# A change to a kernel

A Trainium2 kernel in raw Bass. Each change is traced through the code before it is run; then its result is given, and at the end why.

## The inputs

From the reference program:

~~~python
D_MODEL = 1024
BATCH = 1
SEQ = 512
DEPTH = 1
DEC_BATCH = 1
DEC_SEQ = 256
PAST_LEN = 128
MIX_W = D_MODEL
ATT_W = MIX_W // 2
ATT_HEADS = 4
ATT_V_DIM = ATT_W // ATT_HEADS
ATT_QK_DIM = ATT_V_DIM // 2
ROT_DIM = ATT_QK_DIM // 4
ROPE_THETA = 500000.0
Q_BLOCK = 128
M_W = MIX_W - ATT_W
M_HEADS = 4
M_HEAD_DIM = M_W // M_HEADS
M_CHUNK = 128
CONV_K = 5
N_GATES = 4 * M_HEADS
SPLITS = (ATT_W, ATT_W, ATT_W, M_W, M_W, M_W, M_W, N_GATES)
PROJ_W = sum(SPLITS)
SPLIT_AT = tuple(sum(SPLITS[:j + 1]) for j in range(len(SPLITS) - 1))
PEER_HEADS = 8
PEER_QDIM = 256
PEER_HALF = PEER_QDIM // 2
N_KEYS = 128
N_EXPERTS = N_KEYS * N_KEYS
PEER_TOPK = 16
PEER_BLOCK = 128
PLE_DIM = 256
EPS = 1e-6
kernel_name = "hymba_diffattn_mlstm_peer_encoder"
_drawn_inputs = setup_inputs
def setup_inputs(seed: int = 0) -> dict:
    key = jax.random.key(seed)
    ks = jax.random.split(key, 24)
    f32 = jnp.float32
    nrm = lambda k, shape, scale: jax.random.normal(k, shape, f32) * scale
    gain = lambda k, shape: 1.0 + 0.02 * jax.random.normal(k, shape, f32)
    f_bias = jnp.linspace(3.0, 6.0, M_HEADS, dtype=f32)
    zb = jnp.zeros((M_HEADS,), f32)
    gate_off = jnp.stack([zb, f_bias, zb, f_bias])
    gate_bias = (0.1 * jax.random.normal(ks[6], (DEPTH, 4, M_HEADS), f32) + gate_off).reshape(DEPTH, N_GATES)
    return {
        "x_prompt": nrm(ks[0], (BATCH, SEQ, D_MODEL), 1.0),
        "x_sample": nrm(ks[1], (DEC_BATCH, DEC_SEQ, D_MODEL), 1.0),
        "p_prompt": nrm(ks[2], (DEPTH, BATCH, SEQ, PLE_DIM), 1.0),
        "p_sample": nrm(ks[3], (DEPTH, DEC_BATCH, DEC_SEQ, PLE_DIM), 1.0),
        "norm_mix": gain(ks[4], (DEPTH, D_MODEL)),
        "w_in": nrm(ks[5], (DEPTH, D_MODEL, PROJ_W), D_MODEL ** -0.5),
        "gate_bias": gate_bias,
        "conv_qk": nrm(ks[7], (DEPTH, CONV_K, 2 * M_W), CONV_K ** -0.5),
        "lambda_qk": nrm(ks[8], (DEPTH, 4, ATT_QK_DIM), 0.1),
        "attn_gain": gain(ks[9], (DEPTH, ATT_V_DIM)),
        "mlstm_gain": gain(ks[10], (DEPTH, M_W)),
        "w_out": nrm(ks[11], (DEPTH, MIX_W, D_MODEL), MIX_W ** -0.5),
        "norm_ffn": gain(ks[12], (DEPTH, D_MODEL)),
        "peer_wq": nrm(ks[13], (DEPTH, D_MODEL, PEER_HEADS * PEER_QDIM), D_MODEL ** -0.5),
        "peer_subkeys": nrm(ks[14], (DEPTH, PEER_HEADS, 2, N_KEYS, PEER_HALF), PEER_HALF ** -0.5),
        "peer_u": nrm(ks[15], (DEPTH, N_EXPERTS, D_MODEL), D_MODEL ** -0.5),
        "peer_v": nrm(ks[16], (DEPTH, N_EXPERTS, D_MODEL), PEER_HEADS ** -0.5),
        "norm_ple": gain(ks[17], (DEPTH, D_MODEL)),
        "ple_w_gate": nrm(ks[18], (DEPTH, D_MODEL, D_MODEL), D_MODEL ** -0.5),
        "ple_w_proj": nrm(ks[19], (DEPTH, PLE_DIM, D_MODEL), PLE_DIM ** -0.5),
        "norm_final": gain(ks[20], (D_MODEL,)),
    }
def setup_inputs(seed=0):
    import zlib
    import numpy as np
    out = dict(_drawn_inputs(seed))
    spreads = {}
    factors = {'attn_gain': 9.719,
     'mlstm_gain': 8.529,
     'norm_ffn': 9.068,
     'norm_ple': 64.0,
     'norm_final': 8.674}
    for name, (base, spread) in spreads.items():
        noise = np.random.default_rng([zlib.crc32(name.encode()), seed]).standard_normal(out[name].shape)
        drawn = base * np.exp(spread * noise) if base else spread * noise
        out[name] = __import__('jax').numpy.asarray(drawn.astype(out[name].dtype))
    for name, factor in factors.items():
        out[name] = (out[name] * factor).astype(out[name].dtype)
    return out
~~~

## The kernel

This version passes the check below. Parts that the changes do not touch are left out, as marked.

~~~python
from contextlib import ExitStack
import concourse.bass as bass
from concourse import mybir
ALU = mybir.AluOpType
ACT = mybir.ActivationFunctionType
AX = mybir.AxisListType
F32 = mybir.dt.float32
U32 = mybir.dt.uint32
BF16 = mybir.dt.bfloat16
P = 128
D = 1024
DC = D // P
NT = 6
TOK = NT * P
H = 4
HALF = 8
QK = 64
PH = 8
K16 = 16
NSLOT = PH * K16
# ... lines 21 to 24 left out
NK = 128
NGATE = 16
FIRST_TILE = {"B": 4, "A": 0}
TILES = {"B": 2, "A": 4}
ORDER = ("B", "A")
SEQS = [(0, 4), (4, 2)]
ND = 4
DTOK = ND * P
TU = 8
# ... lines 34 to 38 left out
NS = 2
# ... lines 40 to 56 left out
def mix0(s):
    return 2 * H + 2 * TILES[s]
def proj_end(s, i):
    return (4, 8)[i] if i < 2 else 2 * H + (i - 1) * TILES[s]
def mlstm_slots(s):
    nt = TILES[s]
    steps = [("bc", 0, 0)] + [("weights", 0, j) for j in range(nt)]
    for h in range(H):
        if h + 1 < H:
            steps.append(("bc", h + 1, 0))
        steps += [("out", h, t) for t in range(nt)]
        if h + 1 < H:
            steps += [("weights", h + 1, j) for j in range(nt)]
    n = 3 * nt
    return [steps[len(steps) * i // n:len(steps) * (i + 1) // n] for i in range(n)]
def choice_steps(i):
# ... lines 73 to 103 stand in the diff
    last, uses, out = [-1] * 6, [0] * 6, []
    for r in range(2 * NS * NSLOT):
        b = min(range(3 if r < early else 6 if r < wide else 4), key=lambda n: last[n])
        uses[b] += 1
        out.append((b, last[b] + 1, uses[b]))
        last[b] = r
    return out
FIRST = 14
TILE_SLOTS = 27
def unit_slot(u):
    t, j = divmod(u, P // TU)
    return FIRST + TILE_SLOTS * t + TILE_SLOTS * j // (P // TU)
def plan_up(dots):
    at = [[] for _ in range(NK + 1)]
    sparse = dots[:]
    row = [("row", r // P, r % P) for r in range(NS * NSLOT)]
# ... lines 120 to 125 stand in the diff
    for t in range(ND):
        search = choice_steps(3 + t) if t + 1 < ND else []
        n0 = FIRST + TILE_SLOTS * t
        at[n0] += [("tables", t, 0)]
        for i in range(TILE_SLOTS):
            if search:
                at[n0 + i] += take(search, 1 + (i % 4 == 0))
            if t + 1 == ND:
                at[n0 + i] += take(sparse, 2)
            else:
                at[n0 + i] += take(sparse, 1 + (i % 6 == 5))
        if t + 1 < ND:
            at[n0 + TILE_SLOTS - 1] += [("scale", 3 + t, 0)]
    for n in range(FIRST + ND * TILE_SLOTS, NK - 1):
        at[n] += take(sparse, 3)
# ... lines 141 to 147 stand in the diff
TAIL_SHARE = (5, 5, 5, 5, 5, 4, 2, 0)
TAIL_ROWS = sum(TAIL_SHARE)
LAST_ROWS = LEFT[len(LEFT) - TAIL_ROWS:]
TAIL_PLAN = [take(LAST_ROWS, n) for n in TAIL_SHARE]
LEFT = LEFT[:len(LEFT) - TAIL_ROWS]
DOWN_PLAN = [LEFT[len(LEFT) * n // (NK - 2):len(LEFT) * (n + 1) // (NK - 2)] for n in range(NK - 2)] + [[], []]
def hymba_layer(nc, x_a, x_b, pT_a, pT_b, norm_mix, w_in, gate_w, gate_b, conv_w, lambda_qk, attn_gain,
# ... lines 155 to 157 left out
    with ctx:
        def sb(name, shape, dt=F32):
            return ctx.enter_context(nc.sbuf_tensor(name, shape, dt))
# ... lines 161 to 164 left out
        def view(at, *dims):
# ... lines 166 to 168 left out
            assert at + n <= WORDS, (at, dims)
            v = arena[:, at:at + n]
# ... lines 171 to 182 left out
        X_AT, HT_AT, W_AT = 0, NT * D, NT * D + 4096
# ... lines 184 to 203 left out
        pre, aT, mT, att, vm, mo, av, ws = {}, {}, {}, {}, {}, {}, {}, {}
# ... lines 205 to 220 left out
        junk_sq = wbc[:, 0:P]
# ... lines 222 to 247 left out
        oh = arena[:, HT_AT:HT_AT + 4096].bitcast(BF16).rearrange(
# ... lines 249 to 272 left out
        def tiny(*dims, dt=F32):
            n = 1
            for d in dims:
                n *= d
            v = small[:, spos[0]:spos[0] + n]
            spos[0] += n
            assert spos[0] <= 1024
            if dt != F32:
                v = v.bitcast(dt)
            if len(dims) == 2:
                v = v.rearrange("p (a b) -> p a b", a=dims[0])
            elif len(dims) == 3:
                v = v.rearrange("p (a b c) -> p a b c", a=dims[0], b=dims[1])
            return v
        ident = sb("ident", [P, P])
        gw = sb("gw", [P, 2, DC, 2, 36], BF16)
        gb = tiny(2)
        convw = tiny(2 * H, 5)
        again = tiny(1)
        again08 = tiny(1)
        mgain = tiny(H)
        ropet = tiny(4, 2, HALF)
        ssq = tiny(NT)
        var = tiny(NT)
        rstd = tiny(NT)
        lsum = tiny(2)
        lexp = tiny(2)
        nlam = tiny(1)
        acol = tiny(NT, 36)
        floor = tiny(NT, 36)
        den = tiny(2)
        rden = tiny(2)
        hsum = tiny(2, P)
        mss = tiny(NT * H)
        ass_ = tiny(NT * H)
        mrs = tiny(NT * H)
# ... lines 309 to 315 stand in the diff
        kp = [0]
        def peer_tiny(*dims, dt=F32):
            n = 1
            for d in dims:
                n *= d
            v = pk[:, kp[0]:kp[0] + n]
            kp[0] += n
            assert kp[0] <= PK
            if dt != F32:
                v = v.bitcast(dt)
            if len(dims) == 2:
                v = v.rearrange("p (a b) -> p a b", a=dims[0])
            elif len(dims) == 3:
                v = v.rearrange("p (a b c) -> p a b c", a=dims[0], b=dims[1])
            return v
        topv = peer_tiny(PH, 2, K16)
        topi = peer_tiny(PH, 2, K16, dt=U32)
        topb = peer_tiny(PH * 2 * K16).bitcast(BF16).rearrange("p (h a r u) -> p h a r u", h=PH, a=2, u=2)
        bestv = peer_tiny(PH, K16)
        bestc = peer_tiny(PH, K16, dt=U32)
        rank_u = peer_tiny(NSLOT, dt=U32)
        rank = peer_tiny(NSLOT)
        e1 = peer_tiny(NSLOT)
        e2 = peer_tiny(NSLOT)
        gate = peer_tiny(NSLOT)
        eT = peer_tiny(P).bitcast(BF16).rearrange("p (a n) -> p a n", a=2)
        gT = peer_tiny(P).bitcast(BF16).rearrange("p (a n) -> p a n", a=2)
        iota_f = peer_tiny(NK)
        iota_pairs = peer_tiny(NK).bitcast(BF16).rearrange("p (n u) -> p n u", u=2)
        idx = peer_tiny(NS, NSLOT, dt=U32)
        gate_of = peer_tiny(NS, NSLOT)
        dots = peer_tiny(NS, NSLOT)
        coef = peer_tiny(NS, NSLOT)
        rank_b = peer_tiny(NSLOT // 2).bitcast(BF16)
        iota16_pairs = peer_tiny(K16).bitcast(BF16).rearrange("p (r u) -> p r u", u=2)
        gsum = peer_tiny(PH)
        iota16 = peer_tiny(K16)
        ps = ctx.enter_context(nc.psum_tensor("ps", [P, 8, 512], F32))
# ... lines 354 to 362 left out
        MIXER = ("gates_done", "gates_copied", "proj_done", "proj_copied", "rope_done", "qk_trans", "qk_copied",
                 "conv_done", "silu_done", "gate_abs", "gate_exp", "gate_ln", "rows_done", "cols_trans", "cols_done",
                 "bc_done", "w_exp", "w_mask", "s_done", "ws_ready", "num_done", "num_used", "mem_squared",
                 "sc_done", "nm_done", "prob_exp", "comb_done", "ctr_done", "combT_done", "att_mm", "att_done",
# ... lines 367 to 379 left out
        dots_done, coef_gelu, coef_done = sem("dots_done"), sem("coef_gelu"), sem("coef_done")
# ... lines 381 to 383 left out
        tab_trans, tab_done = sem("tab_trans"), sem("tab_done")
        oh_step, oh_ready = sem("oh_step"), sem("oh_ready")
# ... lines 386 to 433 left out
        def _(sp):
# ... lines 435 to 471 left out
            sp.dma_start(lq, lambda_qk.rearrange("(o a) b -> o a b", o=1).to_broadcast([P, 4, QK])).then_inc(lam_ready, 16)
            for s in ORDER:
# ... lines 474 to 494 left out
                sp.wait_ge(Q[s]["att_done"], nt * H)
# ... lines 496 to 544 left out
            sp.wait_ge(u_split, NK)
# ... lines 546 to 549 left out
            for i in range(2):
                sp.wait_ge(ga_out[i], 16 * NK // 2)
# ... lines 552 to 558 left out
            sp.wait_ge(act_done, NK)
# ... lines 560 to 571 left out
        def _(pool):
# ... lines 573 to 582 left out
            g.tensor_copy(iota_pairs, iota_f.unsqueeze(2).to_broadcast([P, NK, 2])).then_inc(mk, 1)
            g.tensor_copy(iota16_pairs, iota16.unsqueeze(2).to_broadcast([P, K16, 2])).then_inc(mk, 1)
# ... lines 585 to 640 left out
            pool.wait_ge(Q["A"]["num_done"], H * TILES["A"])
# ... lines 642 to 658 left out
        def _(pe):
# ... lines 660 to 792 left out
            def attend(s):
# ... lines 794 to 810 left out
                def values(m):
                    h, t = divmod(m, nt)
                    pe.wait_ge(q["combT_done"], ONCE["combT_done"] * (s == "A") + m + 1)
                    if m >= 2:
                        pe.wait_ge(q["att_done"], m - 1)
# ... lines 816 to 829 left out
            def mix_out(s):
                q, nt = Q[s], TILES[s]
                def turn_heads(t):
                    pe.wait_ge(q["cnorm"], ONCE["cnorm"] * (s == "A") + 2 * (t + 1))
                    if t == 1:
                        pe.wait_ge(q["att_done"], nt * H)
# ... lines 836 to 906 left out
            def up(n):
                pe.wait_ge(u_split, n + 1)
                if n >= 2:
                    pe.wait_ge(gelu_done, n - 1)
                for c in range(DC):
                    for w, x in ((uh, xh), (uh, xl), (ul, xh)):
                        mm = nc.tensor.matmul(ps[:, n % 2, :], w[n % 4][:, c, :], x[:, c, :],
                                              start=(c == 0 and w is uh and x is xh),
                                              stop=(c == DC - 1 and w is ul))
                mm.then_inc(up_done, 1)
            def gate_matrices(u):
                pe.wait_ge(oh_ready, 3 * u + 3)
                if u >= 2:
                    pe.wait_ge(g_evac, u - 1)
                for i in range(TU):
                    for part in range(2):
                        mm = nc.tensor.matmul(ps[:, 2 + 2 * (u % 2) + i // 4, (i % 4) * P:(i % 4 + 1) * P],
                                              oh[:, u % 2, 0, i // 2, :, i % 2], oh[:, u % 2, 2 + part, i // 2, :, i % 2],
                                              start=(part == 0), stop=(part == 1))
                mm.then_inc(g_mm, 1)
            def turn_tables(t):
# ... lines 928 to 931 left out
            units = 0
            for n in range(NK):
# ... lines 934 to 936 left out
                while units < UNITS and unit_slot(units) < n:
                    gate_matrices(units)
                    units += 1
            assert units == UNITS
            pe.wait_ge(gelu_done, NK)
            pe.wait_ge(g_evac, UNITS)
            pe.wait_ge(tab_done, 3 * ND)
            for n in range(NK):
# ... lines 945 to 970 left out
        def _(act):
            a = nc.scalar
            def norm(k, tiles, scratch, loaded=0, ready=None):
# ... lines 974 to 977 left out
                for i, t in enumerate(tiles):
# ... lines 979 to 984 left out
                    a.activation(scratch, X[:, t], ACT.Square, accum_out=ssq[:, t:t + 1]).then_inc(N["ssq"], 1)
# ... lines 986 to 988 left out
            def norm_halves(k, n, into):
                for i in range(2 * n):
                    t, half = i // 2, i % 2
                    act.wait_ge(N["trans"], norms_before(k, "trans") + i + 1)
                    a.activation(into[:, 0, 4 * half:4 * half + 4, t * P:(t + 1) * P],
                                 ps[:, half, :].rearrange("p (c n) -> p c n", c=4), ACT.Copy).then_inc(N["hi"], 1)
            def cast_w(n):
# ... lines 996 to 1002 left out
                for part in range(2):
                    b = 2 * n + part
                    act.wait_ge(raw_ready[b % 3], 16 * (b // 3 + 1))
                    if out_proj:
                        for c in range(4):
                            ins = a.activation(Ws[n % 2][:, 0, 4 * part + c], raw[b % 3][:, c], ACT.Copy,
                                               scale=again08 if part == 0 else mgain[:, c:c + 1])
# ... lines 1010 to 1012 left out
            def norm_copies(k, n, into, first=0):
                for i in range(2 * n):
                    t, half = first + i // 2, i % 2
                    act.wait_ge(N["trans"], norms_before(k, "trans") + i + 1)
                    a.activation(into[:, 4 * half:4 * half + 4, t * P:(t + 1) * P],
                                 ps[:, half, :].rearrange("p (c n) -> p c n", c=4), ACT.Copy).then_inc(N["hT"], 1)
            def take_projection(s, i, grp):
                q, nt = Q[s], TILES[s]
                name = BLOCKS[i][0]
                for f in range(4 if name in ("mq", "mk") else nt):
                    act.wait_ge(q["proj_done"], grp + 1)
                    src = ps[:, 2 + grp % 4, :]
                    if name in ("mq", "mk"):
                        c = f + (4 if name == "mk" else 0)
                        a.activation(pre[s][:, c, 2:2 + nt * P], src[:, 0:nt * P], ACT.Copy).then_inc(q["proj_copied"], 1)
                    elif name == "mv":
                        a.activation(vm[s][:, f, :, 0:P], src.rearrange("p (h e) -> p h e", h=H), ACT.Copy).then_inc(q["proj_copied"], 1)
# ... lines 1030 to 1033 left out
            def forget(s):
                q = Q[s]
                act.wait_ge(q["gate_abs"], ONCE["gate_abs"] * (s == "A") + 1)
                a.activation(gates[s]["e"], gates[s]["e"], ACT.Exp, scale=-1.0).then_inc(q["gate_exp"], 1)
                act.wait_ge(q["gate_exp"], ONCE["gate_exp"] * (s == "A") + 1)
                a.activation(gates[s]["e"], gates[s]["e"], ACT.Ln, bias=1.0).then_inc(q["gate_ln"], 1)
            def columns(s):
# ... lines 1041 to 1045 left out
                a.activation(acol[:, t0:t0 + nt].rearrange("p t n -> p (t n)"), ps[:, 6, 0:nt * 36], ACT.Copy).then_inc(q["cols_done"], 1)
                a.activation(floor[:, t0:t0 + nt].rearrange("p t n -> p (t n)"), ps[:, 7, 0:nt * 36], ACT.Exp, scale=-1.0).then_inc(q["cols_done"], 1)
                act.wait_ge(q["cols_done"], ONCE["cols_done"] * (s == "A") + 2)
            def mixing_slots(s, fill):
# ... lines 1050 to 1059 left out
                def qk_copy(u):
                    act.wait_ge(q["qk_trans"], u + 1)
                    t, part = u % nt, u // nt
                    a.activation(aT[s][:, H * part:H * part + H, t * P:(t + 1) * P],
                                 ps[:, 5, :].rearrange("p (c n) -> p c n", c=4), ACT.Copy).then_inc(q["qk_copied"], 1)
                for slot, between in enumerate(SLOTS[s]):
# ... lines 1066 to 1072 left out
                    if slot < 2 * nt:
                        if slot >= 2:
                            act.wait_ge(q["qk_trans"], slot - 1)
                        elif slot == 0:
                            act.wait_ge(q["conv_done"], ONCE["conv_done"] * (s == "A") + 2 * H)
                        a.activation(stg[s][:, slot % 2], src, ACT.Copy).then_inc(q["proj_copied"], 1)
                    else:
                        a.activation(av[s][:, t], src, ACT.Copy).then_inc(q["proj_copied"], 1)
                    if 1 <= slot <= 2 * nt:
                        qk_copy(slot - 1)
                    if s == "B" and slot % 2 == 1:
                        cast_w(6 + slot // 2)
                    fill("slot", slot)
            def attend(s):
                q, t0, nt = Q[s], FIRST_TILE[s], TILES[s]
                MU = nt * H
                def exps(m):
# ... lines 1090 to 1094 left out
                    for c in range(2):
                        a.activation(prob[:, m % 2, c, 0:nt * P], ps[:, 2 * (m % 2) + c, 0:nt * P], ACT.Exp,
                                     bias=nmax[:, m % 2, c:c + 1], scale=QK ** -0.5,
                                     accum_out=z[:, m % 2, c:c + 1]).then_inc(q["prob_exp"], 1)
                def copy_turned(m):
                    act.wait_ge(q["ctr_done"], ONCE["ctr_done"] * (s == "A") + m + 1)
                    if m >= 2:
                        act.wait_ge(q["att_mm"], m - 1)
                    a.activation(combT[:, m % 2, 0:nt * P], ps[:, 4 + m % 2, 0:nt * P], ACT.Copy).then_inc(q["combT_done"], 1)
# ... lines 1104 to 1114 stand in the diff
                    if 1 <= m <= MU:
                        copy_turned(m - 1)
                    if m >= 2:
                        take_att(m - 2)
            def mix_out(s):
                q, t0, nt = Q[s], FIRST_TILE[s], TILES[s]
# ... lines 1121 to 1124 left out
                for t in range(nt):
                    for k in range(2):
                        act.wait_ge(q["ctrans"], ONCE["ctrans"] * (s == "A") + 2 * t + k + 1)
                        a.activation(catT[s][:, 0, H * k:H * k + H, t * P:(t + 1) * P],
                                     ps[:, 6 * (t % 2) + k, :].rearrange("p (c n) -> p c n", c=4), ACT.Copy).then_inc(q["cat_hi"], 1)
                if s == "B":
                    cast_w(NIN + 2)
            def queries(s):
                q, t0, nt = Q[s], FIRST_TILE[s], TILES[s]
                k = "ffn" + s
                def take_scores(h):
# ... lines 1136 to 1138 left out
                    a.activation(sst[s][:, h % 2], ps[:, 6 + h % 2, 0:nt * P].rearrange("p (t n) -> p t n", t=nt),
                                 ACT.Copy).then_inc(q["ps_copied"], 1)
# ... lines 1141 to 1144 left out
                for h in range(2 * PH):
# ... lines 1146 to 1150 left out
                    a.activation(qT[s][:, h % 2], ps[:, 2 + h % 2, 0:nt * P], ACT.Copy).then_inc(q["pq_copied"], 1)
# ... lines 1152 to 1159 left out
            def cast_u(n):
# ... lines 1161 to 1165 left out
                a.activation(uh[n % 4], uf[:, n % 4].rearrange("p (c n) -> p c n", c=DC), ACT.Copy).then_inc(uh_done, 1)
# ... lines 1167 to 1173 left out
            def background(steps):
                for kind, i, k in steps:
# ... lines 1176 to 1180 left out
                    elif kind == "coef":
                        act.wait_ge(dots_done, i + 1)
                        a.activation(coef[:, i], dots[:, i], ACT.Gelu).then_inc(coef_gelu, 1)
# ... lines 1184 to 1187 left out
            a.activation(gw[:, 0].rearrange("p c k n -> p (c k n)"), gw_raw, ACT.Copy).then_inc(gw_split, 1)
# ... lines 1189 to 1236 left out
            def evacuate(u):
# ... lines 1238 to 1241 left out
                for b in range(2):
                    at = TU * (u % 4) + 4 * b
# ... lines 1244 to 1252 left out
            units = 0
# ... lines 1254 to 1261 left out
            def cast_v(n):
# ... lines 1263 to 1267 left out
                a.activation(vbf[b][:, 0, k], vf[b][:, k], ACT.Copy).then_inc(vh_done, 1)
            def cast_product(n):
                b, k = n // GRP % 2, n % GRP
                act.wait_ge(weighed, n + 1)
                a.activation(abf[b][:, 0, k], af[b][:, k], ACT.Copy).then_inc(ah_done, 1)
            act.wait_ge(up_done, NK)
            act.wait_ge(dots_done, NS)
# ... lines 1275 to 1299 left out
        def _(dve):
            v = nc.vector
            steps = [0]
            def link(ins):
                steps[0] += 1
                ins.then_inc(dve_step, 1)
                dve.wait_ge(dve_step, steps[0])
            def variance(k, tiles, i):
# ... lines 1308 to 1310 left out
                v.reciprocal(var[:, c], var[:, c]).then_inc(N["var"], 1)
            def scaled(k, tiles, i, gain, loads, into):
# ... lines 1313 to 1326 left out
                v.scalar_tensor_tensor(into[:, t % 4 if k in ("finA", "finB") else i % 2], X[:, t], rstd[:, t:t + 1], gain,
                                       ALU.mult, ALU.mult).then_inc(y_ready if k in ("finA", "finB") else N["hn"], 1)
            def low_parts(k, i):
                into = {"mixB": hT["B"], "mixA": hT["A"], "ffnB": hF["B"], "ffnA": hF["A"]}[k]
                for half in range(2):
                    dve.wait_ge(N["hi"], norms_before(k, "hi") + 2 * i + half + 1)
                    at = (slice(None), slice(4 * half, 4 * half + 4), slice(i * P, (i + 1) * P))
                    v.tensor_tensor(into[:, 1][at], ps[:, half, :].rearrange("p (c n) -> p c n", c=4), into[:, 0][at],
                                    ALU.subtract).then_inc(N["hT"], 1)
            def split_w(n):
                for part in range(2):
                    b = 2 * n + part
                    dve.wait_ge(w_hi, b + 1)
                    if NIN <= n < NIN + 2:
                        for c in range(4):
                            ins = v.scalar_tensor_tensor(Ws[n % 2][:, 1, 4 * part + c], raw[b % 3][:, c],
                                                         again08 if part == 0 else mgain[:, c:c + 1],
                                                         Ws[n % 2][:, 0, 4 * part + c], ALU.mult, ALU.subtract)
                    else:
                        ins = v.tensor_tensor(Ws[n % 2][:, 1, 4 * part:4 * part + 4], raw[b % 3],
# ... lines 1347 to 1361 left out
            def gate_rows(s):
# ... lines 1363 to 1369 left out
                v.scalar_tensor_tensor(gates[s]["e"], gates[s]["f"], -1.0, gates[s]["f"], ALU.mult, ALU.max).then_inc(q["gate_abs"], 1)
            def convolve(s, c):
# ... lines 1372 to 1374 left out
                for k in range(5):
# ... lines 1376 to 1378 left out
                    else:
                        ins = v.scalar_tensor_tensor(dst, pre[s][:, c, k:k + n], w, dst, ALU.mult, ALU.add)
# ... lines 1381 to 1395 left out
            def mixing_slots(s, fill):
# ... lines 1397 to 1411 left out
                def mlstm_weights(h, j):
# ... lines 1413 to 1415 left out
                    for d in range(2):
                        lo, hi = (j * P, nt * P) if d == 0 else (0, (j + 1) * P)
                        w = ws[s][:, d, j, lo:hi]
                        ins = v.scalar_tensor_tensor(w, ps[:, 3, lo:hi], KSCALE, w, ALU.mult, ALU.mult)
                    ins.then_inc(q["ws_ready"], 1)
                def mlstm_out(h, t):
# ... lines 1422 to 1431 left out
                    v.scalar_tensor_tensor(hs, num[:, 1, 0:P], rden[:, 1:2], hs, ALU.mult, ALU.add).then_inc(q["num_used"], 1)
                    dve.wait_ge(q["num_used"], ONCE["num_used"] * (s == "A") + m + 1)
                    o = mo[s][:, t, h * P:(h + 1) * P]
                    link(v.tensor_tensor(o, o, hs, ALU.mult))
                    col = (t0 + t) * H + h
                    v.tensor_tensor_reduce(hs, o, o, 1.0, 0.0, ALU.mult, ALU.add, mss[:, col:col + 1]).then_inc(q["mem_squared"], 1)
                dve.wait_ge(q["cols_done"], ONCE["cols_done"] * (s == "A") + 2)
                for slot, between in enumerate(SLOTS[s]):
                    if 1 <= slot <= 2 * nt:
                        rotate(slot - 1)
                    for kind, h, j in between:
                        if kind == "weights":
# ... lines 1444 to 1446 left out
                    if s == "B" and slot % 2 == 1:
                        split_w(6 + slot // 2)
                    fill("slot", slot)
            def attend(s, fill):
                q, nt = Q[s], TILES[s]
                MU = nt * H
                def maxima(m):
                    dve.wait_ge(q["sc_done"], ONCE["sc_done"] * (s == "A") + m + 1)
                    b = 2 * (m % 2)
                    link(v.tensor_reduce(nmax[:, m % 2], ps[:, b:b + 2, 0:nt * P], AX.X, ALU.max, negate=True))
                    v.tensor_scalar(nmax[:, m % 2], nmax[:, m % 2], QK ** -0.5, None, ALU.mult).then_inc(q["nm_done"], 1)
                def combine(m):
                    k = m % 2
# ... lines 1460 to 1469 stand in the diff
                dve.wait_ge(lam_done, 2)
                for m in range(MU + 1):
                    if m < MU:
                        maxima(m)
                    if m >= 1:
                        combine(m - 1)
                        fill("att", m - 1)
            def mix_out(s, fill):
                q, t0, nt = Q[s], FIRST_TILE[s], TILES[s]
                cols = slice(t0 * H, (t0 + nt) * H)
                dve.wait_ge(q["mem_squared"], ONCE["mem_squared"] * (s == "A") + nt * H)
                link(v.tensor_scalar(mrs[:, cols], mss[:, cols], 1.0 / P, EPS, ALU.mult, ALU.add))
                v.reciprocal(mrs[:, cols], mrs[:, cols]).then_inc(q["cvar"], 1)
                dve.wait_ge(q["att_done"], nt * H)
                link(v.tensor_scalar(ars[:, cols], ass_[:, cols], 1.0 / P, EPS, ALU.mult, ALU.add))
                v.reciprocal(ars[:, cols], ars[:, cols]).then_inc(q["cvar"], 1)
                dve.wait_ge(q["crstd"], ONCE["crstd"] * (s == "A") + 2)
                for t in range(nt):
                    for arr, r in ((att[s], ars), (mo[s], mrs)):
                        x = arr[:, t].rearrange("p (h n) -> p h n", h=H)
                        c0 = (t0 + t) * H
                        v.tensor_tensor(x, x, r[:, c0:c0 + H].unsqueeze(2).to_broadcast([P, H, P]),
                                        ALU.mult).then_inc(q["cnorm"], 1)
                def low_cat(t):
                    for k in range(2):
                        dve.wait_ge(q["cat_hi"], ONCE["cat_hi"] * (s == "A") + 2 * t + k + 1)
                        at = (slice(None), slice(H * k, H * k + H), slice(t * P, (t + 1) * P))
                        v.tensor_tensor(catT[s][:, 1][at], ps[:, 6 * (t % 2) + k, :].rearrange("p (c n) -> p c n", c=4),
                                        catT[s][:, 0][at], ALU.subtract).then_inc(q["cat_done"], 1)
# ... lines 1499 to 1518 left out
            def split_u(n):
                dve.wait_ge(uh_done, n + 1)
                x = uf[:, n % 4].rearrange("p (c n) -> p c n", c=DC)
                v.tensor_tensor(ul[n % 4], x, uh[n % 4], ALU.subtract).then_inc(u_split, 1)
# ... lines 1523 to 1547 left out
            def background(plan):
                for kind, i, k in plan:
# ... lines 1550 to 1570 left out
                    elif kind == "look":
                        half, e = ((0, e1), (1, e2))[k // 2]
                        if k % 2 == 0:
# ... lines 1574 to 1580 left out
                            else:
                                v.tensor_copy(e2, c)
                                link(v.tensor_scalar(gate, rank, 4.0, 48.0, ALU.mult, ALU.add))
                                link(v.scalar_tensor_tensor(gate, rank, 16.0, gate, ALU.mult, ALU.min))
                                link(v.tensor_tensor(rank, e2, gate, ALU.subtract))
                            link(v.tensor_copy(rank_b, rank))
                            pairs = rank_b.rearrange("p (s u) -> p s u", u=2)
                            link(v.tensor_tensor(found, pairs.unsqueeze(2).to_broadcast([P, NSLOT // 2, K16, 2]),
                                                 iota16_pairs.unsqueeze(1).to_broadcast([P, NSLOT // 2, K16, 2]), ALU.is_equal))
                        else:
                            per_head = found.rearrange("p (h j) r u -> p h j (r u)", h=PH)
                            keys = topb[:, :, half].rearrange("p h r u -> p h (r u)")
                            link(v.tensor_tensor(per_head, per_head, keys.unsqueeze(2).to_broadcast([P, PH, K16 // 2, 2 * K16]), ALU.mult))
                            link(v.tensor_reduce(e.rearrange("p (s u) -> p s u", u=2), found.rearrange("p s r u -> p s u r"), AX.X, ALU.add))
                    elif kind == "shift":
                        if i < NS:
                            link(v.scalar_tensor_tensor(rank, e1, float(NK), e2, ALU.mult, ALU.add))
                            v.tensor_copy(idx[:, i], rank).then_inc(idx_ready, 1)
                        link(v.tensor_copy(gsum, bestv[:, :, 0]))
                        v.tensor_tensor(bestv, bestv, gsum.unsqueeze(2).to_broadcast([P, PH, K16]), ALU.subtract).then_inc(best_ready, 1)
                    elif kind == "scale":
                        dve.wait_ge(gate_e, i + 1)
                        g3 = gate.rearrange("p (h n) -> p h n", h=PH)
                        link(v.tensor_reduce(gsum, g3, AX.X, ALU.add))
                        link(v.reciprocal(gsum, gsum))
                        into = gate_of[:, i].rearrange("p (h n) -> p h n", h=PH) if i < NS else g3
                        v.tensor_tensor(into, g3, gsum.unsqueeze(2).to_broadcast([P, PH, K16]), ALU.mult).then_inc(gate_ready, 1)
                        dve.wait_ge(gate_ready, i + 1)
                    elif kind == "tables":
                        dve.wait_ge(tab_trans, i + 1)
                        v.tensor_copy(gT[:, 0], ps[:, 6, 2 * P:3 * P]).then_inc(tab_done, 1)
                        v.tensor_copy(eT, ps[:, 6, 0:2 * P].rearrange("p (a n) -> p a n", a=2)).then_inc(tab_done, 1)
                        dve.wait_ge(tab_done, i * 3 + 2)
                        v.tensor_tensor(gT[:, 1], ps[:, 6, 2 * P:3 * P], gT[:, 0], ALU.subtract).then_inc(tab_done, 1)
                        dve.wait_ge(tab_done, i * 3 + 3)
                    elif kind == "dot":
                        r = NSLOT * i + k
                        place, _, uses = PLACES[r]
                        dve.wait_ge(row_ready[place], 16 * uses)
                        x = u_rows[place]
# ... lines 1621 to 1627 stand in the diff
                    elif kind == "row":
                        r = NSLOT * i + k
                        place, _, uses = PLACES[NS * NSLOT + r]
                        dve.wait_ge(row_ready[place], 16 * uses)
                        if k == 0:
                            dve.wait_ge(coef_done, i + 1)
                        dve.wait_ge(row_used, NS * NSLOT + r)
                        x = X[:, 4 + i]
                        v.scalar_tensor_tensor(x, u_rows[place], coef[:, i, k:k + 1], x, ALU.mult, ALU.add).then_inc(row_used, 1)
# ... lines 1637 to 1642 left out
            v.tensor_tensor(gw[:, 1].rearrange("p c k n -> p (c k n)"), gw_raw, gw[:, 0].rearrange("p c k n -> p (c k n)"),
                            ALU.subtract).then_inc(gw_split, 1)
# ... lines 1645 to 1658 left out
            v.tensor_scalar(again08, again, 1.0 - LAM_INIT, None, ALU.mult).then_inc(lam_done, 1)
# ... lines 1660 to 1666 left out
            v.tensor_scalar(nlam, lexp[:, 1:2], lexp[:, 0:1], LAM_INIT, ALU.subtract, ALU.subtract).then_inc(lam_done, 1)
# ... lines 1668 to 1685 left out
            fill("middle", 0)
            mixing_slots("A", fill)
            attend("A", fill)
            mix_out("A", fill)
            queries("A", fill)
            def build(u):
                j = u % (P // TU)
                if u >= 2:
                    dve.wait_ge(g_mm, u - 1)
                units = oh[:, u % 2]
                every_key = iota_pairs.unsqueeze(1).to_broadcast([P, TU // 2, NK, 2])
                def over_keys(table):
                    pairs = table[:, TU * j:TU * j + TU].rearrange("p (t u) -> p t u", u=2)
                    return pairs.unsqueeze(2).to_broadcast([P, TU // 2, NK, 2])
                v.tensor_tensor(units[:, 1], every_key, over_keys(eT[:, 1]), ALU.is_equal).then_inc(oh_step, 1)
                v.tensor_tensor(units[:, 0], every_key, over_keys(eT[:, 0]), ALU.is_equal).then_inc(oh_ready, 1)
                dve.wait_ge(oh_step, u + 1)
                for part in range(2):
                    v.tensor_tensor(units[:, 2 + part], units[:, 1], over_keys(gT[:, part]), ALU.mult).then_inc(oh_ready, 1)
            units = 0
            for n in range(NK):
                if n + 2 < NK:
                    split_u(n + 2)
                tables = [step for step in UP_PLAN[n] if step[0] == "tables"]
                background(tables)
                while units < UNITS and unit_slot(units) <= n:
                    build(units)
                    units += 1
                background([step for step in UP_PLAN[n] if step[0] != "tables"])
            def weigh(n):
# ... lines 1716 to 1721 left out
                v.tensor_tensor(x3, x3, gf[b][:, :, k * PART:(k + 1) * PART], ALU.mult).then_inc(weighed, 1)
            def split_product(n):
                b, k = n // GRP % 2, n % GRP
                dve.wait_ge(ah_done, n + 1)
                v.tensor_tensor(abf[b][:, 1, k], af[b][:, k], abf[b][:, 0, k], ALU.subtract).then_inc(act_done, 1)
            def split_v(n):
                b, k = n // GRP % 2, n % GRP
                dve.wait_ge(vh_done, n + 1)
                v.tensor_tensor(vbf[b][:, 1, k], vf[b][:, k], vbf[b][:, 0, k], ALU.subtract).then_inc(vl_done, 1)
# ... lines 1731 to 1741 left out
            dve.wait_ge(dn_done, NK)
            for t in range(ND):
                for half in range(2):
                    x = X[:, t, half * 512:half * 512 + 512]
                    ins = v.tensor_tensor(x, ps[:, 2 * t + half, :], x, ALU.add)
# ... lines 1747 to 1807 left out
~~~

## The check

Each version is built for the chip and then run in the instruction-level simulator with its race detector on. The run must end, and the outputs must be finite and agree with the reference within bounds. A version can fail by a data race, a semaphore race, a deadlock, NaN or inf, wrong values, a read of memory that it has not written, or a refusal by the build. The simulator fills memory that was never written with NaN and refuses most reads of bytes that still belong to an earlier tile.

## Change 1, to the kernel above

~~~diff
--- before.py
+++ after.py
@@ -73,31 +73,30 @@
     return ([("keys", i, q) for q in range(2 * PH)] + [("cand", i, 0)] + [("best", i, h) for h in range(PH)]
             + [("look", i, k) for k in range(4)] + [("shift", i, 0)])
 SECOND = choice_steps(1)
-SEARCH_FIRST = choice_steps(0) + SECOND[:2 * PH] + [("scale", 0, 0)] + SECOND[2 * PH:]
+SEARCH_FIRST = choice_steps(0) + [("scale", 0, 0)]
 DOTS = [("dot", r // P, r % P) for r in range(NS * NSLOT)]
 def take(steps, n):
     out = steps[:n]
     del steps[:n]
     return out
 def plan_mixing():
-    search = SEARCH_FIRST[:]
+    search, second = SEARCH_FIRST[:], SECOND[:]
     dots = DOTS[:]
     at = {}
     for c in range(2 * H):
         at["conv", c] = take(search, 2 if c else 0)
-    at["middle", 0] = take(search, len(search) - 22)
+    at["middle", 0] = take(search, len(search))
     for i in range(3 * TILES["A"]):
-        at["slot", i] = take(search, 2) + take(dots, 1)
+        at["slot", i] = take(dots, 2)
     for m in range(H * TILES["A"]):
-        at["att", m] = []
-    at["cat", 0] = take(dots, 4) + [("scale", 1, 0)]
+        at["att", m] = take(dots, 1 if m % 2 and m > 2 else 0)
     for g in range(2 * TILES["A"]):
-        if 1 <= g < TILES["A"]:
-            at["cat", g] = take(dots, 4 if g < 3 else 0)
-        at["out", g] = take(dots, (4, 4, 4, 4, 4, 4, 2, 0)[g])
+        if g < TILES["A"]:
+            at["cat", g] = take(dots, 4 if g < 2 else 0)
+        at["out", g] = take(dots, (2, 2, 2, 2, 4, 4, 2, 0)[g])
     for q in range(2 * PH):
-        at["wq", q] = take(dots, 4 if q < 12 else 2 if q < 15 else 0)
-    return at, search + dots
+        at["wq", q] = take(second, 2) + take(dots, 2 if q < 15 else 0)
+    return at, dots
 def dots_at(plan, points):
     return sum(1 for p in points for step in plan[p] if step[0] == "dot")
 def row_places(early, wide):
@@ -120,6 +119,7 @@
     cut = sum(1 for d in dots if d[1] == 0)
     sparse = dots[:cut] + [("coef", 0, 0)] + dots[cut:] + [("coef", 1, 0)] + row
     search = choice_steps(2)
+    at[0] += [("scale", 1, 0)]
     for n in range(FIRST):
         at[n] += take(search, -(-CHOICE_STEPS // (FIRST - 2)))
     at[FIRST - 1] += [("scale", 2, 0)]
@@ -141,7 +141,7 @@
     return at, sparse
 MIX_PLAN, LEFT = plan_mixing()
 EARLY = dots_at(MIX_PLAN, [("slot", i) for i in range(3 * TILES["A"])])
-LATER = [("cat", t) for t in range(TILES["A"])] + [("out", g) for g in range(2 * TILES["A"])]
+LATER = [("att", m) for m in range(H * TILES["A"])] + [("cat", t) for t in range(TILES["A"])] + [("out", g) for g in range(2 * TILES["A"])]
 WIDE = EARLY + dots_at(MIX_PLAN, LATER + [("wq", q) for q in range(12)])
 PLACES = row_places(EARLY, WIDE)
 UP_PLAN, LEFT = plan_up(LEFT)
@@ -309,7 +309,7 @@
         ars = tiny(NT * H)
         nmax = tiny(2, 2)
         z = tiny(2, 2)
-        rz = tiny(2)
+        rz = tiny(4, 2)
         nl = tiny(1)
         PK = 3304
         pk = sb("pk", [P, PK])
@@ -1104,11 +1104,12 @@
                 def take_att(m):
                     h, t = divmod(m, nt)
                     act.wait_ge(q["att_mm"], m + 1)
-                    a.activation(att[s][:, t, h * P:(h + 1) * P], ps[:, 6 + m % 2, 0:P], ACT.Copy)
+                    r0 = rz[:, m % 4, 0:1]
+                    a.activation(att[s][:, t, h * P:(h + 1) * P], ps[:, 6 + m % 2, 0:P], ACT.Copy, scale=r0)
                     if m >= 1:
                         act.wait_ge(q["att_done"], m)
                     col = (t0 + t) * H + h
-                    a.activation(junk_sq, ps[:, 6 + m % 2, 0:P], ACT.Square, accum_out=ass_[:, col:col + 1]).then_inc(q["att_done"], 1)
+                    a.activation(junk_sq, ps[:, 6 + m % 2, 0:P], ACT.Square, scale=r0, accum_out=ass_[:, col:col + 1]).then_inc(q["att_done"], 1)
                 for m in range(MU + 2):
                     if m < MU:
                         exps(m)
@@ -1460,10 +1461,9 @@
                     dve.wait_ge(q["prob_exp"], ONCE["prob_exp"] * (s == "A") + 2 * (m + 1))
                     if m:
                         dve.wait_ge(q["comb_done"], ONCE["comb_done"] * (s == "A") + m)
-                    link(v.reciprocal(rz, z[:, k]))
+                    link(v.reciprocal(rz[:, m % 4], z[:, k]))
                     p0, p1 = prob[:, k, 0, 0:nt * P], prob[:, k, 1, 0:nt * P]
-                    v.tensor_scalar(p0, p0, rz[:, 0:1], None, ALU.mult)
-                    link(v.tensor_scalar(nl, rz[:, 1:2], nlam, None, ALU.mult))
+                    link(v.tensor_scalar(nl, rz[:, m % 4, 1:2], nlam, z[:, k, 0:1], ALU.mult, ALU.mult))
                     if m >= 2:
                         dve.wait_ge(q["ctr_done"], ONCE["ctr_done"] * (s == "A") + m - 1)
                     v.scalar_tensor_tensor(comb[:, k, 0:nt * P], p1, nl, p0, ALU.mult, ALU.add).then_inc(q["comb_done"], 1)
@@ -1621,7 +1621,7 @@
                         v.tensor_tensor_reduce(x, x, xn[:, i], 1.0, 0.0, ALU.mult, ALU.add, dots[:, i, k:k + 1]).then_inc(row_used, 1)
                         if k == NSLOT - 1:
                             dve.wait_ge(row_used, r + 1)
-                            v.memset(rz, 0.0).then_inc(dots_done, 1)
+                            v.memset(rz[:, 0], 0.0).then_inc(dots_done, 1)
                     elif kind == "coef":
                         dve.wait_ge(coef_gelu, i + 1)
                         v.tensor_tensor(coef[:, i], coef[:, i], gate_of[:, i], ALU.mult).then_inc(coef_done, 1)
~~~

### Trace

1. The diff, in order.
 - `SEARCH_FIRST` becomes choice 0 plus `("scale",0,0)`. `SECOND` is now spread by `plan_mixing`.
 - `plan_mixing`: middle takes all of `search`. Slots get 2 dots, att some, cat/out fewer, and wq gets 2 search steps plus 2 dots. `("scale",1,0)` leaves `("cat",0)`.
 - `plan_up`: `at[0]` gains `("scale",1,0)`.
 - `LATER` gains the att points, which touches `WIDE`, `PLACES` and the `u_rows` places.
 - `rz` goes from `tiny(2)` to `tiny(4, 2)`.
 - `take_att` applies `scale=r0` in the Copy and the Square (PSUM banks 6 and 7, `att`, `ass_`).
 - `combine` uses `rz[:, m % 4]`, drops the scaling of `p0`, and folds `z[:, k, 0:1]` into `nl`.
 - The memset that signals `dots_done` writes `rz[:, 0]`.

2. Attention arithmetic. Before: p0/z0 + p1·nlam/z1. After: `comb` = p0 + p1·(nlam·z0/z1), and the ACT copy multiplies by 1/z0. The result is the same. The Square takes the same scale, so `ass_` sums the same quantity. `r0` is a [P,1] fp32 pointer scale, legal on ScalarE. The two pointer scalars of `nl`, `nlam` and `z`, are both F32, which meets the shared-dtype rule for VectorE pointer scalars.

3. Is `rz[:, m % 4]` overwritten while ACT reads it? Slot 0 is written by combine(0), then by combine(4). combine(4) waits on `prob_exp` for unit 4, which ACT increments in exps(4). Loop trip 3 on ACT ends with take_att(1), which issues `act.wait_ge(q["att_done"], 1)`, so unit 0's reads are finished before exps(4) is issued. The same holds for m=11 against 15. In the forward direction, `link` on the reciprocal precedes `comb_done`, then `ctr_done`, `combT_done` and `att_mm`, on which take_att waits. Ordered.

4. Removed producer: the in-place `p0` scaling had no wait of its own. `scalar_tensor_tensor` reads `p0` after the `prob_exp` wait, and `link` on `nl` stands before its use. `z[:, k]` is read no later than `comb`. The ACT wait that guards reuse of `prob`/`z` is in lines left out, but `comb_done` comes after both reads.

5. Space: `tiny` grows by 6 words. The printed allocations come to 2+40+1+1+4+64+18+4+1+432+4+256+72+24+4+4+8+1 = 940 words, under 1024. The memset of `rz[:, 0]` writes [P,2], after attention has ended. Fine.

6. Search order. Choice has 16+1+8+4+1 = 30 steps. wq takes 2 per q: q=0..14 consume all 30, so `("shift",1,0)` stands in `("wq",14)` and `("scale",1,0)` in `at[0]`, ahead of search 2. `gate` is scratch in look k=2 of choice 1. scale 0 ends in middle, before that. No clobber on DVE.

7. Does ACT produce `gate_e` = 2? scale waits `dve.wait_ge(gate_e, i + 1)`. On ACT only `mixing_slots(s, fill)` takes a `fill`, while `attend(s)`, `mix_out(s)` and `queries(s)` do not. Formerly shift 1 lay in a slot, and now it lies in wq 14. Whether ACT's `queries` runs the wq steps is in lines left out. The suspicion stays open, and it would be a hang at up n=0. The memory behind `found` and the stored scores, now read during wq, is also unprinted.

8. Dots in mixing, counted.
 - Old: slots 12; cat 4+4+4 = 12; out 4·6+2 = 26; wq 12·4+3·2 = 54. Total 104, leaving 152.
 - New: slots 12·2 = 24; att m=3,5,7,9,11,13,15 gives 7; cat 4+4 = 8; out 2·4+4+4+2+0 = 18; wq 15·2 = 30. Total 87, leaving 169.
 87 is below 128, so no dot of i=1 runs before `idx[:, 1]` exists.

9. Room in `plan_up` for `sparse`. n=0..13 take only `search`. For t=0,1,2 there are 27 trips, with `1 + (i % 6 == 5)` adding at i=5,11,17,23: 31 each, 93 in all. For t=3: 27·2 = 54. n=122..126 take 3 each: 15. Total 162.
 - Old: 152 dots + 2 coefs = 154 ≤ 162, so every dot and both coefs ran in up, with 8 rows.
 - New: 169+2 = 171 > 162. `sparse` is 41 dots of i=0, coef 0, 128 dots of i=1, coef 1, then 256 rows. The first 162 end at dot i=1, k=119. Left over are dots k=120..127, coef 1 and 256 rows: 265 steps.

10. Does anything catch the overflow? The lines from `return at, sparse` to `UP_PLAN, LEFT = plan_up(LEFT)` are all printed and have no assert. `TAIL_ROWS` = 31 comes off the end, leaving 234. `DOWN_PLAN[n]` slices 234 over 126: n=0 gets LEFT[0:1], n=1 [1:3], n=2 [3:5], n=3 [5:7], n=4 [7:9]. So dot k=127 of i=1, the one whose memset does `.then_inc(dots_done, 1)` to value 2, sits in down slot 4.

11. Who waits on `dots_done` = 2? After the up phase ACT has `act.wait_ge(up_done, NK)` and then `act.wait_ge(dots_done, NS)`, with NS = 2. Only after it can ACT's down work follow: `cast_v` (`vh_done`) and `cast_product` (`ah_done`). On DVE, `split_v(n)` waits `dve.wait_ge(vh_done, n + 1)` and `split_product(n)` waits `dve.wait_ge(ah_done, n + 1)`.

12. Could DVE reach slot 4 without ACT? The DVE down loop is in lines left out, but down slots 0 to 3 carry the splits for parts 0 onward. `split_v(0)` needs `vh_done` ≥ 1 and `split_product(0)` needs `ah_done` ≥ 1, both from an ACT that is still held. Only a loop that ran five slots of background before its first split would escape, and spreading DOWN_PLAN over NK slots speaks against it. ACT thus waits for DVE's dot 127, and DVE waits for ACT's first cast. PE stops too, since its operands come from those splits. A cycle.

13. Other places. att dots enter `LATER`, so r=24..30 use six places. Pool has `pool.wait_ge(Q["A"]["num_done"], H * TILES["A"])`, which fits freeing the mLSTM memory first, though the lines around it are unprinted.

14. Weighing. The rz rotation and the folded scale hold. The count of 171 against 162 puts the last dots behind an ACT wait that precedes the down phase, and that does not depend on schedule. Step 7, if real, would be an earlier hang of the same class. A race from re-placed buffers is possible but unsupported by printed lines. The forecast is a deadlock around the start of the down projection.

Verdict before the run: it deadlocks (chance of passing: 8 in 100).

### Result

The version deadlocked.

~~~text
DeadlockException: Deadlock detected!
simulate(): machine quiescent with 8 timeline(s) still parked — deadlock:
  Core 0: DVE waits for ACT, ACT waits for DVE.
  Core 0: DVE is stuck at I-21281 (TensorTensor, kernel.py:1730): vh_done (Sem239) is 0 and must be >= 1. ACT I-16637 (Activation, kernel.py:1269) would add 1, but comes 1 instruction after I-16636, where ACT is stuck; 127 more instructions would add to it.
  Core 0: ACT is stuck at I-16636 (EventSemaphore, just before kernel.py:1269): dots_done (Sem208) is 1 and must be >= 2. DVE I-21336 (Memset, kernel.py:1624) would add 1, but comes 38 instructions after I-21281, where DVE is stuck.
  Core 0: PL is stuck at I-1998 (RegisterMove, just before kernel.py:615): row_used (Sem207) is 248 and must be >= 249. DVE I-23281 (ISA, kernel.py:1621) would add 1, but comes 10 instructions after I-21281, where DVE is stuck; 263 more instructions would add to it.
  Core 0: PE is stuck at I-10893 (EventSemaphore, just before kernel.py:951): vl_done (Sem240) is 0 and must be >= 1. DVE I-21281 (TensorTensor, kernel.py:1730) would add 1, but DVE is stuck at it; 127 more instructions would add to it.
  Core 0: SP is stuck at I-464 (DMACopy, kernel.py:520): vl_done (Sem240) is 0 and must be >= 2. DVE I-21281 (TensorTensor, kernel.py:1730) would add 1, but DVE is stuck at it; 127 more instructions would add to it.
~~~

## Trying a fix

Steps 8 to 12 found it: the message's ACT holds dots_done at 1 of 2 before the line 1269 cast, while DVE's line 1730 split wants vh_done ≥ 1, 38 instructions before the line 1624 memset. Up needs 171 places; a denser rate there supplies them, leaving mixing placements alone.

~~~diff
--- before.py
+++ after.py
@@ -134,5 +134,5 @@
                 at[n0 + i] += take(sparse, 2)
             else:
-                at[n0 + i] += take(sparse, 1 + (i % 6 == 5))
+                at[n0 + i] += take(sparse, 1 + (i % 3 == 2))
         if t + 1 < ND:
             at[n0 + TILE_SLOTS - 1] += [("scale", 3 + t, 0)]
~~~

Three tiles now take 36 steps each: 108 + 54 + 15 = 177, enough for 169 dots, both coefs and 6 rows. Coef 1 is step 171, in slot 124, where the version before the change also had it. LEFT keeps 250 rows. No buffer place or mixing count moves. The old run got past mixing; the remaining risks are wrong values and a down-phase fault that the deadlock hid, in lines left out. Chance of passing: 84 in 100.

The patched version passed the check.

The check confirms the plan: with 177 places in the up phase the run ends, without a race and within bounds; it was not run on a chip. The patch cures the fault and adds no wait. The change is kept whole. Against the kernel before the change, two rows move from the up phase to later, since six run there and not eight. The printed lines show no second place to mend.

## Why change 1 failed

The rule is that a step which raises a semaphore up to the value that another engine awaits must be placed before any step of its own engine that needs work which that other engine does only after its wait for that value. Here it comes from `act.wait_ge(dots_done, NS)`, which stands before ACT's down work. Before the change 104 dots ran in mixing, so 152 + 2 = 154 steps fitted in the 162 places. Only that margin protected the order, since no printed assert does.

A chip would very likely hang too (not run). The Trainium skill's page on debugging hangs names an unsatisfiable set of semaphore waits as a cause, and ScalarE and VectorE queues are strict FIFO by its PSUM page.

The trace in hindsight. The forecast before the change's run was right. Step 9 decided it, with 171 against 162, and steps 10 and 11 carried it to `dots_done`.

Step 12 guessed the order of the left-out down loop, and the message bears it out: DVE is held at its first `vh_done` wait. Step 7's open doubt about `gate_e` is settled, since DVE got past `("scale", 1, 0)` and reached the down phase. Its doubt about the memory behind `found` and step 13's about the re-placed dots are settled as far as the simulator goes: the patched version keeps both placements and passed with the race detector on.

To carry over. When a change moves steps between hand-counted phases of a schedule, add up what each phase can take and compare it with what must finish there. Then check whether any step that spills over signals a semaphore that another engine awaits before the next phase.
